# A change to a kernel

A Trainium2 kernel in raw Bass. Each change is traced through the code before it is run; then its result is given, and at the end why.

## The inputs

From the reference program:

~~~python
D_MODEL = 1024
BATCH = 1
SEQ = 256
DEPTH = 1
HEAD_DIM = 64
N_HEADS_MOBA = 8
N_HEADS_SB = 8
MOBA_WIDTH = N_HEADS_MOBA * HEAD_DIM
SB_WIDTH = N_HEADS_SB * HEAD_DIM
N_BRANCHES = 2
IN_WIDTH = 3 * MOBA_WIDTH + 3 * SB_WIDTH + N_BRANCHES * D_MODEL
MOBA_BLOCK = 256
MOBA_TOPK = 3
MOBA_Q_CHUNK = 16
SB_Q_BLOCK = 128
D_FF = 2816
CONV_WIDTH = 3
REL_BUCKETS = 32
REL_MAX_DIST = 128
NORM_EPS = 1e-6
NEG_INF = -1e30
DEPTH_2 = 2
GRID_W = 64
CTX_LEN = 256
EPS = 1e-6
A_WIDTH = D_MODEL // 2
A_CONV_W = 31
B_GROUPS = 4
B_WIDTH = D_MODEL // 2
B_GROUP_DIM = B_WIDTH // B_GROUPS
C_WIDTH = D_MODEL // 2
C_CONV_W = 3
N_Q_HEADS = (D_MODEL // 2) // HEAD_DIM
N_KV_HEADS = max(N_Q_HEADS // 4, 1)
Q_GROUP = N_Q_HEADS // N_KV_HEADS
ATT_WIDTH = N_Q_HEADS * HEAD_DIM
KV_WIDTH = N_KV_HEADS * HEAD_DIM
WINDOW = 128
BLOCK = 128
ROPE_BASE = 10000.0
NEG_INF_2 = -1e30
EVEN_IN = 3 * A_WIDTH + 2 * B_WIDTH
EVEN_MIX = A_WIDTH + B_WIDTH
ODD_MIX = C_WIDTH + ATT_WIDTH
def setup_inputs(seed=0):
    out = dict(first_inputs(seed))
    for name, value in second_inputs(seed + 1).items():
        if name != "x":
            out[name + "_2"] = value
    return out
def setup_inputs(seed=0):
    import zlib
    import numpy as np
    out = dict(_drawn_inputs(seed))
    spreads = {}
    factors = {'b_conv': 4.628,
     'ctx_2': 16.248,
     'c_ctx_2': 7.575,
     'e_norm_2': 8.0,
     'e_b_mod_2': 5.238,
     'e_a_conv_b_2': 8.0,
     'e_a_ln_g_2': 8.0,
     'e_a_ln_b_2': 8.0,
     'e_a_pw_b_2': 8.0,
     'o_norm_2': 7.673,
     'o_b_mod_2': 3.637,
     'o_sink_2': 8.0,
     'final_norm_2': 8.43}
    for name, (base, spread) in spreads.items():
        noise = np.random.default_rng([zlib.crc32(name.encode()), seed]).standard_normal(out[name].shape)
        drawn = base * np.exp(spread * noise) if base else spread * noise
        out[name] = __import__('jax').numpy.asarray(drawn.astype(out[name].dtype))
    for name, factor in factors.items():
        out[name] = (out[name] * factor).astype(out[name].dtype)
    return out
~~~

## The kernel

This version passes the check below. Parts that the changes do not touch are left out, as marked.

~~~python
import numpy as np
from contextlib import ExitStack
import concourse.bass as bass
from concourse import mybir
F32 = mybir.dt.float32
F32R = mybir.dt.float32r
BF16 = mybir.dt.bfloat16
ALU = mybir.AluOpType
ACT = mybir.ActivationFunctionType
AX_X = mybir.AxisListType.X
P = 128
T = 256
D = 1024
KT = D // P
HD = 64
NH = 8
FF_STEPS = 11
CHUNK = 2048
RAW = 4
SPL = 3
EPS = 1e-6
# ... lines 22 to 24 left out
LIN_QKV, LIN_GATE, LIN_BR, LIN_OUT, LIN_FFN = 0, 12, 20, 24, 28
LIN_EIN = LIN_FFN + 3 * FF_STEPS
# ... lines 27 to 30 left out
N_LIN = LIN_OOUT + 4
# ... lines 32 to 34 left out
LIN_OPEN = 1
ADA_SC_M, ADA_SH_M, ADA_GT_M, ADA_SH_F, ADA_SC_F, ADA_GT_F = 0, 4, 8, 12, 16, 20
E_SC, E_SH, E_GT, O_SC, O_SH, O_GT = 24, 28, 32, 36, 40, 44
CONV_W = 31
CONV_VECTOR = {2: [(0, 0, 13)], 3: [(0, 13, 25)], 4: [(0, 25, 31), (2, 0, 4)], 5: [(2, 4, 16)], 6: [(2, 16, 28)],
               7: [(2, 28, 31), (3, 0, 14)], 8: [(3, 14, 31)]}
# ... lines 41 to 46 stand in the diff
    for j in range(LIN_BR + 3):
        order += [("lin", j)] if j else []
        n = int(j % 3 == 2) if j < LIN_GATE else 0 if j == LIN_GATE else 2 if j < LIN_BR - 1 else 1
# ... lines 50 to 62 stand in the diff
        m += n
        order += [("lin", j)]
    assert m == N_MOD
    return order
ORDER = stream_order()
RAW_OF_LIN = [0] * N_LIN
RAW_OF_MOD = [0] * N_MOD
for _r, (_kind, _n) in enumerate(ORDER):
    (RAW_OF_LIN if _kind == "lin" else RAW_OF_MOD)[_n] = _r
# ... lines 72 to 75 left out
VEC = {}
_at = 0
for _n, _s in VEC_SIZES:
    VEC[_n] = _at
    _at += _s
N_VEC = _at
C0 = {"ident": 0, "ones": 128}
# ... lines 83 to 88 left out
def build(nc, xs_d, cond_d, vec_d, rel_d, w_d, fw_d, c0_d, c1_d, c2_d, c3_d, diff_d, out_d):
    ctx = ExitStack()
    with ctx:
# ... lines 92 to 94 left out
        def sem(name):
            if name not in sems:
                sems[name] = ctx.enter_context(nc.semaphore(name))
            return sems[name]
# ... lines 99 to 101 left out
        h_hi = sb("h_hi", [P, KT, 2 * T], F32R)
        h_lo = sb("h_lo", [P, KT, 2 * T], F32R)
        g_hi = sb("g_hi", [P, 2, T], F32R)
        g_lo = sb("g_lo", [P, 2, T], F32R)
        xs = sb("xs", [P, KT, 2 * T])
        vec = sb("vec", [P, N_VEC])
        c0 = sb("c0", [P, N_C0])
        modv = sb("modv", [P, 4 * N_MOD])
        coef = sb("coef", [P, 48])
        small = sb("small", [P, 64])
# ... lines 112 to 116 left out
        arena = sb("arena", [P, 10496])
        att = sb("att", [P, 7 * 384])
        rstd = sb("rstd", [P, 2 * T])
        bank = [ctx.enter_context(nc.psum_tensor(f"bank{i}", [P, 512], F32)) for i in range(4)]
        wide = ctx.enter_context(nc.psum_tensor("wide", [P, 4, 512], F32))
        proj = arena[:, 0:6144].rearrange("p (c n) -> p c n", n=512)
        gate = arena[:, 6144:10240]
        cond_ada = gate[:, 3072:4096]
        onehot = gate[0:33, 2048:2432]
        urow = gate[0:8, 2432:2816]
# ... lines 127 to 132 stand in the diff
        past, bound = consts[:, 384:768], consts[:, 768:1152]
        prob, sb_t, sb_r, sb_e = (att[:, 384 * i:384 * (i + 1)] for i in range(4))
        pt = [att[:, 384 * 4:384 * 5], att[:, 384 * 5:384 * 6]]
        aw = att[:, 384 * 6:384 * 7]
        mix = arena[:, 0:2048]
# ... lines 138 to 144 stand in the diff
        fw = consts[:, 1024:1536]
        fold = consts[:, 1024:2048].rearrange("p (g c n) -> p g c n", g=4, c=2)
        UW = T + 30
        u_pad = arena[:, 0:4 * 2 * UW].rearrange("p (t s n) -> p t s n", t=4, s=2)
        b_val = arena[:, 2304:4352].rearrange("p (t n) -> p t n", n=512)
        sgate = arena[:, 4352:8448].rearrange("p (t n) -> p t n", n=512)
        conv = arena[:, 8448:10496].rearrange("p (t n) -> p t n", n=512)
        ln_tmp = arena[:, 0:2048].rearrange("p (t n) -> p t n", n=512)
        glu = arena[:, 4352:5376].rearrange("p (t n) -> p t n", n=512)
# ... lines 154 to 171 left out
        def col(name, i):
            return vec[:, bass.ds(VEC[name] + i, 1)]
        def modc(m, t, v=0):
            return modv[:, mod_col(m, t, v):mod_col(m, t, v) + 1]
        def shift_col(base, k, v=0):
# ... lines 177 to 183 left out
        def halves(b):
            return b[:, 0:T], b[:, T:2 * T]
        def mod_row(base, v):
# ... lines 187 to 212 stand in the diff
            return slice(s * T, (s + 1) * T), 2 * i + t
        block = ctx.enter_context(nc.Block())
        @block.sync
        def _(sp):
            def load(r, slot, freed=None):
                if freed is not None:
                    sp.wait_ge(sem("lo_done" if freed[0] == "lin" else "mod_done"), freed[1] + 1)
                src = w_d[bass.ds(r, 1), :, :].rearrange("a p n -> (a p) n")
                sp.dma_start(raw[:, slot, :], src).then_inc(sem(f"arrived{slot}"), 16)
            for r in range(MOD_FIRST + 4):
                load(r, r % RAW, ORDER[r - RAW] if r >= RAW else None)
            sp.wait_ge(sem("mod_done"), MOD_FIRST)
# ... lines 225 to 239 stand in the diff
                sp.dma_start(out_d[:, 2 * q:2 * q + 2, :], xs[:, 2 * q:2 * q + 2, 0:T]).then_inc(sem("stored"), 16)
            sp.wait_ge(sem("stored"), 64)
        @block.gpsimd
        def _(pool):
            pool.memset(zeros[:, :], 0.0).then_inc(sem("zeros_set"), 1)
            for h in range(NH):
                pool.wait_ge(sem("sb_ln"), h + 1)
                pool.wait_ge(sem("sb_relu"), h + 1)
                nc.gpsimd.tensor_tensor(sb_r, sb_r, sb_t, ALU.add).then_inc(sem("sb_sum"), 1)
                pool.wait_ge(sem("sb_sum"), h + 1)
                nc.gpsimd.tensor_tensor(sb_r, sb_r, past, ALU.mult).then_inc(sem("sb_kept"), 1)
            def product(c):
                pool.wait_ge(sem("gelu_done"), c + 1)
# ... lines 253 to 262 stand in the diff
            n = 0
            for t in (1, 3):
                pool.wait_ge(sem("conv_opened"), 1 if t == 1 else 2)
                for k in range(1, CONV_W):
# ... lines 267 to 272 left out
                    nc.gpsimd.tensor_tensor(acc, acc, prod, ALU.add).then_inc(sem("prod_used"), 1)
                    n += 1
            for g in range(4):
                pool.wait_ge(sem("y_b_raw"), g + 1)
                pool.wait_ge(sem("ein_evac"), 10)
                nc.gpsimd.tensor_tensor(y_b[:, g, :], y_b[:, g, :], sgate[:, 4 + g, :], ALU.mult).then_inc(sem("y_b"), 1)
        @block.scalar
        def _(act):
            me = Steps(act, "act_steps")
            act.dma_start(cond_ada, bass.AP(cond_d.tensor, 0, [[0, P], [1, D]])).then_inc(sem("cond_ada_loaded"), 16)
            act.dma_start(rel[0:32, :], rel_d).then_inc(sem("rel_loaded"), 16)
            act.dma_start(onehot, c1_d[0:33, 1152:1536]).then_inc(sem("rel_loaded"), 16)
            act.dma_start(xs[:, :, 0:T], xs_d[:, :, 0:T]).then_inc(sem("x_loaded"), 16)
            act.dma_start(c0[:, :], c0_d).then_inc(sem("c0_loaded"), 16)
            act.dma_start(vec[:, :], vec_d).then_inc(sem("vec_loaded"), 16)
            def split(j, slot=None, rslot=None, arrived=None):
                if isinstance(j, int):
                    if j >= N_LIN:
                        return
                    r = RAW_OF_LIN[j]
                    slot, rslot, arrived = j % SPL, r % RAW, 16 * (r // RAW + 1)
                act.wait_ge(sem(f"arrived{rslot}"), arrived)
                if not isinstance(j, int) or j >= SPL:
                    act.wait_ge(sem("lin_done"), LIN_OPEN + j - (SPL - 1))
                nc.scalar.copy(w_hi[:, slot, :], raw[:, rslot, :]).then_inc(sem("hi_done"), 1)
# ... lines 298 to 304 left out
            def square(name, k):
                s = NORMS[name][1]
                nc.scalar.activation(square_tmp(name)[:, k, :], xs[:, k, s * T:(s + 1) * T],
                                     ACT.Square).then_inc(sem(f"sq_{name}"), 1)
            def rstd_of(name):
                n, s = NORMS[name][:2]
                act.wait_ge(sem("sumsq"), n + 1)
# ... lines 312 to 314 left out
                nc.scalar.activation(out, out, ACT.Exp, scale=-0.5).then_inc(sem("rstd_ready"), 1)
            def shift_hi(name):
                n, s, _, (sh, v), before = NORMS[name]
                for k in range(KT):
                    act.wait_ge(sem("normed"), before + k + 1)
                    nc.scalar.activation(h_hi[:, k, s * T:(s + 1) * T], norm_tmp[:, k, :], ACT.Identity,
                                         bias=shift_col(sh, k, v), scale=1.0).then_inc(sem("norm_hi"), 1)
            eps_col = small[:, 63:64]
            eps2_col = small[:, 59:60]
            EPS_AP = eps_col
# ... lines 325 to 351 left out
                    act.wait_ge(sem("lin_done"), LIN_OPEN + j + 1)
# ... lines 353 to 357 left out
            for h in range(NH + 1):
# ... lines 359 to 400 left out
                if h < NH:
                    act.wait_ge(sem("lin_done"), LIN_OPEN + j + 1)
                    nc.scalar.copy(gate[:, 512 * h:512 * (h + 1)], bank[j % 2][:, :]).then_inc(sem("gate_evac"), 1)
            act.wait_ge(sem("pv_done"), NH)
            nc.scalar.copy(h_hi[:, 3::4, T:2 * T], wide[:, 3, :].rearrange("p (a n) -> p a n", a=2)).then_inc(sem("att_hi"), 1)
# ... lines 406 to 426 left out
            for i in range(4):
                split(LIN_OUT + i + 2)
                for k in range(2 * i, 2 * i + 2):
                    act.wait_ge(sem("out_evac"), k + 1)
                    square("ffn", k)
            rstd_of("ffn")
            shift_hi("ffn")
            rstd_of("even_ctx")
            def conv_first(which, dst, c, src=None):
                for t in range(2):
# ... lines 437 to 484 stand in the diff
            nc.scalar.copy(fold[:, :, 1, :], bank[1][:, :].rearrange("p (g n) -> p g n", g=4)).then_inc(sem("fold_ready"), 1)
            def chunk_banks(i):
                b = 2 * (i % 2)
                return wide[:, b:b + 2, :]
            def fourier_evac(g):
                for s in range(2):
# ... lines 491 to 493 left out
                    nc.scalar.copy(four[s], bank[2 * s][:, :]).then_inc(sem("four_ready"), 1)
            def fourier_out(g):
                act.wait_ge(sem("four_b"), g + 1)
                nc.scalar.copy(y_b[:, g, :], bank[1][:, :]).then_inc(sem("y_b_raw"), 1)
            n_prod = 0
            for i in range(10):
                split(LIN_EIN + i + 2)
                for t, k0, k1 in CONV_SCALAR.get(i, ()):
                    act.wait_ge(sem("glu_done"), 1 if t == 1 else 2)
                    act.wait_ge(sem("pads_set"), 2)
                    for k in range(k0, k1):
                        acc, src = conv_part(t, k, "scalar")
                        if k == 0:
                            nc.scalar.activation(acc, src, ACT.Identity, bias=col("a_conv_b", t),
                                                 scale=col("a_conv_w", t)).then_inc(sem("conv_opened"), 1)
# ... lines 509 to 513 left out
                        nc.scalar.activation(prod, src, ACT.Copy,
                                             scale=col("a_conv_w", 4 * k + t)).then_inc(sem("prod_ready"), 1)
                        n_prod += 1
                act.wait_ge(sem("lin_done"), LIN_OPEN + LIN_EIN + i + 1)
# ... lines 518 to 529 left out
                ins.then_inc(sem("ein_evac"), 1)
# ... lines 531 to 545 left out
            for t in range(5):
                if t < 4:
                    act.wait_ge(sem("ln_scaled"), t + 1)
                    me.mark(nc.scalar.activation(conv[:, t, :], conv[:, t, :], ACT.Silu, bias=col("ln_b", t),
                                                 scale=col("ln_g", t)))
# ... lines 551 to 558 left out
            act.wait_ge(sem("lin_done"), LIN_OPEN + LIN_PW + 1)
# ... lines 560 to 584 left out
                act.wait_ge(sem("lin_done"), LIN_OPEN + j + 1)
# ... lines 586 to 602 left out
                act.wait_ge(sem("lin_done"), LIN_OPEN + LIN_OIN + 3 + c + 1)
# ... lines 604 to 646 left out
            for k in range(KT):
                act.wait_ge(sem("oout_evac"), k + 1)
                square("last", k)
                nc.scalar.activation(last_x[:, k, :], xs[:, k, 0:T], ACT.Copy,
                                     scale=col("final_norm", k)).then_inc(sem("last_scaled"), 1)
            rstd_of("last")
        @block.vector
        def _(dve):
            me = Steps(dve, "dve_steps")
            def mod(m, rslot, arrived, j, slot, both=None):
                if both is None:
                    both = E_SC <= m < O_GT
                    vecs = ((0, cond_ada),) if m < E_SC else ((0, cond[:, 0, :]), (1, cond[:, 1, :]))[:1 + both]
                else:
                    vecs = ((0, cond[:, 0, :]), (1, cond[:, 1, :])) if both else ((0, cond_ada),)
                dve.wait_ge(sem(f"arrived{rslot}"), arrived)
                if not isinstance(j, int) or j >= SPL:
                    dve.wait_ge(sem("lin_done"), LIN_OPEN + j - (SPL - 1))
                if not isinstance(m, int) or m:
                    dve.wait_ge(sem("mod_done"), m)
                for v, c in vecs:
                    if v:
                        me.mark(last)
                        me.wait()
                    for t in range(2):
                        last = nc.vector.scalar_tensor_tensor(
                            w_lo[:, slot, D * t:D * (t + 1)], raw[:, rslot, D * t:D * (t + 1)], 1.0, c, ALU.mult, ALU.mult,
                            accum_out=modv[:, bass.ds(4 * m + 2 * t + v, 1)])
                last.then_inc(sem("mod_done"), 1)
# ... lines 676 to 684 left out
            def split(j, slot=None, rslot=None, mod_before=None, done=0):
                if isinstance(j, int):
                    if j >= N_LIN:
                        return
                    slot, rslot = j % SPL, RAW_OF_LIN[j] % RAW
                if isinstance(j, int):
                    for mod_before in mods_before(j)[done:]:
                        mod_static(mod_before, j)
                    mod_before = (mods_before(j) or [None])[-1]
                if mod_before is not None:
                    dve.wait_ge(sem("mod_done"), mod_before + 1)
                dve.wait_ge(sem("hi_done"), j + 1)
                nc.vector.tensor_tensor(w_lo[:, slot, :], raw[:, rslot, :], w_hi[:, slot, :].bitcast(F32),
                                        ALU.subtract).then_inc(sem("lo_done"), 1)
            def coefficients(at, gain, scale_cols):
                nc.vector.scalar_tensor_tensor(coef[:, at:at + 8], scale_cols, 1.0, vec[:, VEC[gain]:VEC[gain] + 8],
                                               ALU.add, ALU.mult).then_inc(sem("coef_ready"), 1)
            batches = []
            def mod_bias(m0, m1):
# ... lines 704 to 706 left out
                dst, bias = modv[:, a:b], vec[:, VEC["mod_bias"] + a:VEC["mod_bias"] + b]
                if one:
                    dst, bias = (z.rearrange("p (c v) -> p c v", v=2)[:, :, 0] for z in (dst, bias))
# ... lines 710 to 716 left out
                dve.wait_ge(sem("rstd_ready"), n + 1)
                dve.wait_ge(sem("coef_ready"), coefs_before)
# ... lines 719 to 722 left out
                                                       ALU.mult, ALU.mult).then_inc(sem("normed"), 1)
# ... lines 724 to 787 left out
            for i in range(4):
                split(LIN_BR + i + 2)
                n, two = i // 2, i % 2
                dve.wait_ge(sem("lin_done"), LIN_OPEN + LIN_BR + i + 1)
# ... lines 792 to 798 left out
                else:
                    if n:
                        dve.wait_ge(sem("mixed"), n)
                    nc.vector.tensor_tensor(mix2, src, g, ALU.mult).then_inc(sem("br_evac"), 1)
                    dve.wait_ge(sem("br_evac"), i + 1)
                    nc.vector.tensor_tensor(m, m, mix2, ALU.add).then_inc(sem("mixed"), 1)
                    dve.wait_ge(sem("mixed_hi"), n + 1)
                    nc.vector.tensor_tensor(h_lo[:, 4 * n:4 * n + 4, 0:T], m.rearrange("p (k n) -> p k n", n=T),
                                            h_hi[:, 4 * n:4 * n + 4, 0:T].bitcast(F32),
                                            ALU.subtract).then_inc(sem("mixed_lo"), 1)
            for i in range(4):
                split(LIN_OUT + i + 2)
                if i < 3:
                    dve.wait_ge(sem("lin_done"), LIN_OPEN + LIN_OUT + i + 1)
                for t in range(2):
# ... lines 814 to 816 left out
                    if k == 7:
                        dve.wait_ge(sem("lin_done"), LIN_OPEN + LIN_OUT + 4)
                    src = halves(bank[i % 2])[t] if k < 7 else bank[0][:, 0:T]
                    nc.vector.scalar_tensor_tensor(xs[:, k, 0:T], src, shift_col(ADA_GT_M, k),
                                                   xs[:, k, 0:T], ALU.mult, ALU.add).then_inc(sem("out_evac"), 1)
            norm("ffn", 2)
            def conv_taps(which, dst, c, src=None):
                src = src or bank[which]
                dve.wait_ge(sem("tap2"), 4 * c + 2 * which + 2)
                for t in range(2):
                    tile = 2 * c + t + (22 if which else 0)
                    me.mark(nc.vector.scalar_tensor_tensor(dst[:, t, 1:T], src[:, t * T:(t + 1) * T - 1],
                                                           col("w_conv", 44 + tile), dst[:, t, 1:T], ALU.mult, ALU.add))
                me.wait()
                for t in range(2):
                    tile = 2 * c + t + (22 if which else 0)
                    ins = nc.vector.scalar_tensor_tensor(dst[:, t, 2:T], src[:, t * T:(t + 1) * T - 2],
                                                         col("w_conv", tile), dst[:, t, 2:T], ALU.mult, ALU.add)
# ... lines 835 to 860 stand in the diff
            for k in range(KT):
                if k % 2 == 0:
                    if k < 6:
                        dve.wait_ge(sem("down_bank"), k // 2 + 1)
                    else:
                        dve.wait_ge(sem("lin_done"), LIN_OPEN + LIN_EIN)
# ... lines 867 to 883 stand in the diff
                if i in (2, 4):
                    dve.wait_ge(sem("ein_evac"), i)
                    dst = u_pad[:, i - 2:i, :, 15:15 + T]
                    nc.vector.tensor_tensor(dst, dst, glu.rearrange("p t (s n) -> p t s n", s=2),
                                            ALU.mult).then_inc(sem("glu_done"), 1)
                for t, k0, k1 in CONV_VECTOR.get(i, ()):
# ... lines 890 to 901 left out
            for t in range(4):
                nc.vector.scalar_tensor_tensor(conv[:, t, :], bank[2][:, :], -1.0 / 512, conv[:, t, :],
                                               ALU.mult, ALU.add).then_inc(sem("centered"), 1)
            dve.wait_ge(sem("ln_rstd"), 1)
            for t in range(6):
                if t < 4:
                    nc.vector.tensor_tensor(conv[:, t, :], conv[:, t, :], rstd[:, :], ALU.mult).then_inc(sem("ln_scaled"), 1)
                if t >= 2:
                    dve.wait_ge(sem("u_hi"), t - 1)
                    nc.vector.tensor_tensor(h_lo[:, t - 2, :], conv[:, t - 2, :], h_hi[:, t - 2, :].bitcast(F32),
                                            ALU.subtract).then_inc(sem("u_lo"), 1)
            for t in range(4):
                if t < 3:
                    dve.wait_ge(sem("pw_tile"), t + 1)
                else:
                    dve.wait_ge(sem("lin_done"), LIN_OPEN + LIN_PW + 1)
# ... lines 918 to 935 left out
                    dve.wait_ge(sem("lin_done"), LIN_OPEN + LIN_EOUT + i + 1)
# ... lines 937 to 947 left out
            dve.wait_ge(sem("lin_done"), LIN_OPEN + LIN_EOUT + 4)
# ... lines 949 to 990 left out
                    dve.wait_ge(sem("lin_done"), LIN_OPEN + LIN_OIN + 3 + c + 1)
# ... lines 992 to 1040 left out
                    dve.wait_ge(sem("lin_done"), LIN_OPEN + LIN_OOUT + i + 1)
# ... lines 1042 to 1046 left out
                        dve.wait_ge(sem("lin_done"), LIN_OPEN + LIN_OOUT + 4)
# ... lines 1048 to 1052 left out
            dve.wait_ge(sem("rstd_ready"), 7)
# ... lines 1054 to 1057 left out
        def _(pe):
            mm = nc.tensor.matmul
            ident, ones = c0[:, 0:P], c0[:, P:2 * P]
            def triple(out, w, x, start, stop, skip=False):
                for n, (a, b) in enumerate(((0, 0), (0, 1), (1, 0))):
                    last = mm(out, w[a], x[b], start=start and n == 0, stop=stop and n == 2, skip_group_check=skip)
                return last
            def whl(slot, a, n):
                return w_hi[:, slot, a:a + n], w_lo[:, slot, a:a + n]
            def hhl(k, a, n):
                return h_hi[:, k, a:a + n], h_lo[:, k, a:a + n]
            def features(j, slot, outs, a, n, order=None, ready=None):
                pe.wait_ge(sem("lo_done"), j + 1)
                order = order or [(k, k) for k in range(KT)]
                for m in range(2):
                    for i, (k, hk) in enumerate(order):
                        if ready and m == 0:
                            ready(hk)
                        last = triple(outs[m], whl(slot, 256 * k + P * m, P), hhl(hk, a, n), i == 0, i == KT - 1)
                last.then_inc(sem("lin_done"), 1)
            def tokens(j, slot, outs, a):
                pe.wait_ge(sem("lo_done"), j + 1)
# ... lines 1080 to 1082 left out
                last.then_inc(sem("lin_done"), 1)
# ... lines 1084 to 1089 left out
                        last.then_inc(sem("lin_done"), LIN_OPEN)
                    if k == KT - 1:
                        last.then_inc(sem("sumsq"), 1)
            def staggered(j, first, second, ready):
                pe.wait_ge(sem("lo_done"), j + 2)
# ... lines 1095 to 1101 left out
                                last.then_inc(sem("lin_done"), 1)
                for k in range(KT):
                    last = triple(second[1], whl((j + 1) % SPL, 256 * k + P, P), hhl(k, 0, T), k == 0, k == KT - 1)
                last.then_inc(sem("lin_done"), 1)
            def tile_ready(name):
                return lambda k: pe.wait_ge(sem("norm_lo"), NORMS[name][4] + k + 1)
# ... lines 1108 to 1186 left out
                pe.wait_ge(sem("lo_done"), j + 1)
# ... lines 1188 to 1195 left out
                last.then_inc(sem("lin_done"), 1)
            pe.wait_ge(sem("gate_evac"), 8)
            for half in range(2):
                pe.wait_ge(sem("mixed_lo"), half + 1)
                for i in range(2):
                    j = LIN_OUT + i
                    if not half:
                        pe.wait_ge(sem("lo_done"), j + 1)
# ... lines 1204 to 1207 left out
                    if half:
                        last.then_inc(sem("lin_done"), 1)
            for i in (2, 3):
# ... lines 1211 to 1216 left out
                pe.wait_ge(sem("lo_done"), j + 1)
                for m in range(2):
                    if m:
                        pe.wait_ge(sem("out_evac"), 6)
                    for k in range(KT):
                        last = triple(bank[1 - m][:, 0:T], whl(j % SPL, 256 * k + P * m, P), hhl(k, 0, T), k == 0, k == KT - 1)
                    last.then_inc(sem("lin_done" if m else "out_half"), 1)
            sum_squares("ffn", (4, 5))
            sum_squares("even_ctx", range(4))
            sum_squares("ffn", (6, 7))
            sum_squares("even_ctx", range(4, KT))
            pe.wait_ge(sem("zeros_set"), 1)
            for b in range(4):
                mm(wide[:, b, :], zeros[:, 0:P], zeros[:, :], start=True, stop=False, skip_group_check=True)
# ... lines 1231 to 1250 stand in the diff
            for m in range(KT):
                for k in range(2):
                    last = triple(wide[:, m // 2, (m % 2) * T:(m % 2 + 1) * T], whl(j % SPL, 1024 * k + P * m, P),
# ... lines 1254 to 1264 stand in the diff
            def fourier_a(g):
                if g:
                    pe.wait_ge(sem("four_ready"), 2 * g)
                else:
                    pe.wait_ge(sem("fold_ready"), 2)
                    pe.wait_ge(sem("ein_evac"), 6)
# ... lines 1271 to 1275 left out
            def fourier_b(g):
# ... lines 1277 to 1279 left out
                for s in range(2):
                    for q, (part, table) in enumerate(((0, cos_l), (1, sin_l))):
                        for lt in range(2):
# ... lines 1283 to 1305 stand in the diff
                    fourier_a(i - 6)
            fourier_b(3)
            pe.wait_ge(sem("four_ready"), 8)
            for n, t in enumerate((0, 2, 1, 3)):
# ... lines 1310 to 1319 left out
            pe.wait_ge(sem("lo_done"), LIN_PW + 1)
            pe.wait_ge(sem("ein_evac"), 10)
            for m in range(4):
# ... lines 1323 to 1326 left out
                last.then_inc(sem("pw_tile" if m < 3 else "lin_done"), 1)
            order = [(k, (k + 4) % KT) for k in range(KT)]
# ... lines 1329 to 1336 left out
            pe.wait_ge(sem("lo_done"), j + 1)
# ... lines 1338 to 1355 left out
            pe.wait_ge(sem("lo_done"), j + 1)
# ... lines 1357 to 1360 left out
                        tile_ready("odd_ctx")(k)
# ... lines 1362 to 1366 left out
            last.then_inc(sem("lin_done"), 1)
            pe.wait_ge(sem("q_raw"), 3)
            pe.wait_ge(sem("rstd_ready"), 6)
# ... lines 1370 to 1376 left out
                    pe.wait_ge(sem("lo_done"), j + 1)
# ... lines 1378 to 1387 left out
                    last.then_inc(sem("lin_done"), 1)
# ... lines 1389 to 1449 left out
                pe.wait_ge(sem("lo_done"), LIN_OOUT + i + 1)
# ... lines 1451 to 1455 left out
                last.then_inc(sem("lin_done"), 1)
# ... lines 1457 to 1460 left out
            pe.wait_ge(sem("lo_done"), j + 1)
# ... lines 1462 to 1466 left out
                last.then_inc(sem("lin_done" if m else "oout_half"), 1)
                sum_squares("last", range(6) if m == 0 else (6, 7))
def shape_constants():
    f = np.float32
    i, j = np.meshgrid(np.arange(P), np.arange(P), indexing="ij")
    c0 = np.concatenate([np.eye(P), np.ones((P, P))], 1).astype(f)
# ... lines 1473 to 1490 left out
    scale = 1.0 / np.sqrt(T * P)
# ... lines 1492 to 1525 left out
def kernel(**inputs):
# ... lines 1527 to 1530 left out
    xs = np.concatenate([x.T.reshape(8, P, T), cx.T.reshape(8, P, T)], 2).transpose(1, 0, 2)
    wi = a["w_in"][0]
    part = [wi[:, 512 * i:512 * (i + 1)] for i in range(6)] + [wi[:, 3072:]]
    lin = []
    for b in (0, 3):
        for n in range(3):
            lin += k8(part[b + n])
    lin += k8(part[6])
    bm, bs = k4(a["w_br_moba"][0]), k4(a["w_br_sb"][0])
    lin += [bm[0], bs[0], bm[1], bs[1]]
# ... lines 1541 to 1550 stand in the diff
    lin += k4(a["e_a_pw_w_2"][0])
    lin += k8(a["e_w_out_2"][0])
    oi = a["o_w_in_2"][0]
    heads = [0, 4, 1, 5, 2, 6, 3, 7]
    hperm = np.concatenate([np.arange(HD * h, HD * (h + 1)) for h in heads])
    cb, cc, cxx, cg = (k8(oi[:, 512 * i:512 * (i + 1)]) for i in range(4))
    q, kv, og = oi[:, 2048:2560][:, hperm], oi[:, 2560:2816], oi[:, 2816:3328][:, hperm]
    lin += k8(q) + k8(kv) + [cc[0], cxx[0], cc[1], cxx[1]] + cb + cg + k8(og)
# ... lines 1559 to 1563 left out
    mod = sc_m + sh_m + gt_m + sh_f + sc_f + gt_f
# ... lines 1565 to 1571 left out
    bias = [ba[D:2 * D], ba[:D], ba[2 * D:3 * D], ba[3 * D:4 * D], ba[4 * D:5 * D], ba[5 * D:]]
    for b in (a["e_b_mod_2"][0], a["o_b_mod_2"][0]):
        bias += [b[D:2 * D], b[:D], b[2 * D:]]
    bias = np.repeat(tiles(np.concatenate(bias)), 2, axis=1)
    sink = np.broadcast_to(a["o_sink_2"][0][None, :], (P, 8))
    vec = np.concatenate([bias, tiles(a["g_mix"][0]), tiles(a["g_ffn"][0]), tiles(a["g_final"]),
# ... lines 1578 to 1583 left out
    c0, c1, c2, c3 = shape_constants()
# ... lines 1585 to 1594 left out
~~~

## The check

Each version is built for the chip and then run in the instruction-level simulator with its race detector on. The run must end, and the outputs must be finite and agree with the reference within bounds. A version can fail by a data race, a semaphore race, a deadlock, NaN or inf, wrong values, a read of memory that it has not written, or a refusal by the build. The simulator fills memory that was never written with NaN and refuses most reads of bytes that still belong to an earlier tile.

## Change 1, to the kernel above

~~~diff
--- before.py
+++ after.py
@@ -41,6 +41,10 @@
 CONV_SCALAR = {2: [(1, 0, 7)], 3: [(1, 7, 14)], 4: [(1, 14, 21)], 5: [(1, 21, 28)], 6: [(1, 28, 31), (3, 0, 6)],
                7: [(3, 6, 17)], 8: [(3, 17, 28)], 9: [(3, 28, 31)]}
 PRODS = 3
+def ffn_up(c):
+    return LIN_FFN + (0 if c == 0 else 3 * c - 1 if c < FF_STEPS - 1 else 28)
+def ffn_down(c):
+    return LIN_FFN + (4 + 3 * c if c < FF_STEPS - 3 else 22 + c)
 def stream_order():
     order = [("lin", 0)] + [("mod", m) for m in range(MOD_FIRST)]
     m = MOD_FIRST
@@ -50,13 +54,10 @@
         order += [("mod", m + k) for k in range(n)]
         m += n
     order += [("lin", j) for j in range(LIN_BR + 3, LIN_FFN + 1)]
-    order += [("mod", m), ("lin", LIN_FFN + 1)]
-    m += 1
-    for i in range(FF_STEPS - 1):
-        j = LIN_FFN + 2 + 3 * i
-        order += [("lin", j), ("lin", j + 1), ("mod", m), ("lin", j + 2)]
-        m += 1
-    order += [("lin", LIN_EIN - 1)]
+    for j in range(LIN_FFN + 1, LIN_EIN):
+        n = int(j == LIN_FFN + 1 or j in [ffn_down(c) for c in range(FF_STEPS - 3)] or j in (ffn_up(10) + 1, ffn_down(10)))
+        order += [("mod", m + k) for k in range(n)] + [("lin", j)]
+        m += n
     for j in range(LIN_EIN, N_LIN):
         n = int(LIN_EIN + 2 <= j < LIN_EIN + 4 or LIN_EOUT < j < LIN_EOUT + 4 or LIN_OIN + 4 <= j < LIN_OIN + 8)
         order += [("mod", m + k) for k in range(n)]
@@ -127,6 +128,7 @@
         norm_tmp = att[:, 0:2048].rearrange("p (k n) -> p k n", n=T)
         gain_sq = arena[:, 4096:6144].rearrange("p (k n) -> p k n", n=T)
         rstd2 = arena[:, 6144:6400]
+        gain_col = small[:, 48:56]
         TREV = 3
         trev = consts[:, 1152:1152 + TREV * T].rearrange("p (h n) -> p h n", n=T)
         anti8, tri8, all8 = (consts[:, P * i:P * (i + 1)] for i in range(3))
@@ -138,7 +140,12 @@
         mix2 = arena[:, 2048:3072]
         cv = arena[:, 3072:3584].rearrange("p (t n) -> p t n", n=T)
         cg = arena[:, 3584:4096].rearrange("p (t n) -> p t n", n=T)
+        gain_rows = arena[:, 6400:7424].rearrange("p (k n) -> p k n", n=P)
         last_x = gain_sq
+        def ffn_g(c):
+            if c == FF_STEPS - 2:
+                return h_hi[:, 0:2, T:2 * T], h_lo[:, 0:2, T:2 * T]
+            return g_hi[:, :, :], g_lo[:, :, :]
         cos_l = consts[:, 0:512].rearrange("p (l n) -> p l n", n=T)
         sin_l = consts[:, 512:1024].rearrange("p (l n) -> p l n", n=T)
         dft_d = att[:, 2048:2304]
@@ -187,26 +194,20 @@
             return modv[:, 4 * base:4 * base + 16].rearrange("p (k v) -> p k v", v=2)[:, :, v]
         class Steps:
             def __init__(self, eng, name):
-                self.eng, self.sem, self.base, self.off = eng, sem(name), 0, 0
+                self.eng, self.sem, self.base = eng, sem(name), 0
             def mark(self, ins):
                 self.base += 1
                 ins.then_inc(self.sem, 1)
             def value(self):
-                return self.off + self.base
+                return self.base
             def wait(self):
                 self.eng.wait_ge(self.sem, self.value())
-            def enter(self, i, per):
-                self.off, self.per, self.start = i * per, per, self.base
-            def leave(self, count):
-                assert self.base - self.start == self.per, (self.base, self.start, self.per)
-                self.base = self.start + self.per * count
-                self.off = 0
         NORMS = {"mix": (0, 0, 0, (ADA_SH_M, 0), 0), "ffn": (1, 0, 8, (ADA_SH_F, 0), 8),
                  "even_ctx": (2, 1, 24, (E_SH, 1), 24), "even_x": (3, 0, 16, (E_SH, 0), 16),
                  "odd_x": (4, 0, 32, (O_SH, 0), 32), "odd_ctx": (5, 1, 40, (O_SH, 1), 40),
                  "last": (6, 0, None, None, None)}
         def square_tmp(name):
-            return gain_sq if name in ("even_ctx", "odd_ctx") else norm_tmp
+            return gain_sq if name in ("even_x", "even_ctx", "odd_ctx") else norm_tmp
         def eout_evacuated(k, s):
             return 2 * k + s + 1 if k < 6 else 7 + k + 2 * s
         def eout_k(i, t, s):
@@ -225,15 +226,7 @@
             with sp.Fori(0, LIN_GATE // 3) as i:
                 for n in range(4):
                     load(4 * i + MOD_FIRST + 4 + n, n, ("lin", 3 * i + n) if n < 3 else ("mod", i + MOD_FIRST))
-            r0 = RAW_OF_LIN[LIN_FFN]
-            for r in range(RAW_OF_LIN[LIN_GATE] + 4, r0 + 3):
-                load(r, r % RAW, ORDER[r - RAW])
-            with sp.Fori(0, FF_STEPS - 1) as i:
-                for n, (kind, first, step) in enumerate((("lin", LIN_FFN - 1, 3), ("lin", LIN_FFN, 3),
-                                                         ("mod", E_SH, 1), ("lin", LIN_FFN + 1, 3))):
-                    load(4 * i + r0 + 3 + n, (r0 + 3 + n) % RAW, (kind, step * i + first))
-            r1 = r0 + 3 + 4 * (FF_STEPS - 1)
-            for r in range(r1, len(ORDER)):
+            for r in range(RAW_OF_LIN[LIN_GATE] + 4, len(ORDER)):
                 load(r, r % RAW, ORDER[r - RAW])
             for q in range(4):
                 sp.wait_ge(sem("last_done"), 2 * (q + 1))
@@ -253,10 +246,10 @@
                 pool.wait_ge(sem("value_conv"), c + 1)
                 nc.gpsimd.tensor_tensor(cv, cv, cg, ALU.mult).then_inc(sem("ffn_mult"), 1)
                 pool.wait_ge(sem("g_hi_done"), c + 1)
-                nc.gpsimd.tensor_tensor(g_lo[:, :, :], cv, g_hi[:, :, :].bitcast(F32), ALU.subtract).then_inc(sem("g_lo_done"), 1)
-            product(0)
-            with pool.Fori(0, FF_STEPS - 1) as i:
-                product(i + 1)
+                hi, lo = ffn_g(c)
+                nc.gpsimd.tensor_tensor(lo, cv, hi.bitcast(F32), ALU.subtract).then_inc(sem("g_lo_done"), 1)
+            for c in range(FF_STEPS):
+                product(c)
             pool.wait_ge(sem("ffn_down_evac"), 8)
             pool.memset(u_pad[:, :, :, 0:15], 0.0).then_inc(sem("pads_set"), 1)
             pool.memset(u_pad[:, :, :, 15 + T:UW], 0.0).then_inc(sem("pads_set"), 1)
@@ -437,48 +430,52 @@
                     tile = 2 * c + t + (22 if which else 0)
                     nc.scalar.activation(dst[:, t, :], (src or bank[which])[:, t * T:(t + 1) * T], ACT.Identity,
                                          bias=col("b_conv", tile), scale=col("w_conv", 88 + tile)).then_inc(sem("tap2"), 1)
-            split(LIN_FFN + 2)
-            act.wait_ge(sem("lin_done"), LIN_OPEN + LIN_FFN + 1)
-            conv_first(0, cv, 0, bank[2])
-            split(LIN_FFN + 3)
-            act.wait_ge(sem("lin_done"), LIN_OPEN + LIN_FFN + 2)
-            conv_first(1, cg, 0)
-            act.wait_ge(sem("gate_conv"), 1)
-            nc.scalar.activation(cg, cg, ACT.Gelu_apprx_tanh).then_inc(sem("gelu_done"), 1)
-            act.wait_ge(sem("ffn_mult"), 1)
-            nc.scalar.copy(g_hi[:, :, :], cv).then_inc(sem("g_hi_done"), 1)
-            j0, r0 = LIN_FFN + 2, RAW_OF_LIN[LIN_FFN + 2]
-            with act.Fori(0, FF_STEPS - 1) as i:
-                j = 3 * i + j0
-                split(j + 2, (j0 + 2) % SPL, (r0 + 3) % RAW, 16 * i + 16 * ((r0 + 3) // RAW + 1))
+            def value_part(c):
+                j = ffn_up(c)
+                split(j + 2)
                 act.wait_ge(sem("lin_done"), LIN_OPEN + j + 1)
-                act.wait_ge(sem("g_lo_done"), i + 1)
-                conv_first(0, cv, i + 1)
-                split(j + 3, (j0 + 3) % SPL, (r0 + 4) % RAW, 16 * i + 16 * ((r0 + 4) // RAW + 1))
-                act.wait_ge(sem("lin_done"), LIN_OPEN + j + 2)
-                conv_first(1, cg, i + 1)
-                split(j + 4, (j0 + 4) % SPL, (r0 + 5) % RAW, 16 * i + 16 * ((r0 + 5) // RAW + 1))
-                act.wait_ge(sem("gate_conv"), i + 2)
+                if c:
+                    act.wait_ge(sem("g_lo_done"), c)
+                conv_first(0, cv, c, bank[2] if c == 0 else None)
+            def gate_part(c):
+                j = ffn_up(c) + 1
+                split(j + 2)
+                act.wait_ge(sem("lin_done"), LIN_OPEN + j + 1)
+                conv_first(1, cg, c)
+            def product_hi(c):
+                act.wait_ge(sem("gate_conv"), c + 1)
                 nc.scalar.activation(cg, cg, ACT.Gelu_apprx_tanh).then_inc(sem("gelu_done"), 1)
-                act.wait_ge(sem("ffn_mult"), i + 2)
-                act.wait_ge(sem("lin_done"), LIN_OPEN + j + 3)
-                nc.scalar.copy(g_hi[:, :, :], cv).then_inc(sem("g_hi_done"), 1)
-            split(LIN_EIN + 1)
+                act.wait_ge(sem("ffn_mult"), c + 1)
+                if 0 < c < FF_STEPS - 2:
+                    act.wait_ge(sem("lin_done"), LIN_OPEN + ffn_down(c - 1) + 1)
+                elif c == FF_STEPS - 1:
+                    act.wait_ge(sem("lin_done"), LIN_OPEN + ffn_down(c - 2) + 1)
+                nc.scalar.copy(ffn_g(c)[0], cv).then_inc(sem("g_hi_done"), 1)
+            act.wait_ge(sem("gain_col"), 2)
+            for k in range(KT):
+                nc.scalar.activation(gain_rows[:, k, :], c0[:, C0["ones"]:C0["ones"] + P], ACT.Copy,
+                                     scale=gain_col[:, k:k + 1]).then_inc(sem("gain_rows"), 1)
+            for c in range(FF_STEPS):
+                value_part(c)
+                gate_part(c)
+                if 0 < c < FF_STEPS - 2 or c == FF_STEPS - 1:
+                    split(ffn_down(c - 1 if c < FF_STEPS - 2 else c - 2) + 2)
+                product_hi(c)
+            split(ffn_down(FF_STEPS - 2) + 2)
+            split(ffn_down(FF_STEPS - 1) + 2)
             load_ln_exp()
             for k in range(KT):
                 act.wait_ge(sem("ffn_down_evac"), k + 1)
-                nc.scalar.activation(norm_tmp[:, k, :], xs[:, k, 0:T], ACT.Square).then_inc(sem("sq_even_x"), 1)
-                nc.scalar.activation(gain_sq[:, k, :], xs[:, k, 0:T], ACT.Square,
-                                     scale=col("g_final", k)).then_inc(sem("sq_even_x"), 1)
+                square("even_x", k)
             act.wait_ge(sem("sumsq"), 4)
-            nc.scalar.activation(rstd[:, 0:T], bank[2][:, 0:T], ACT.Ln, bias=EPS_AP,
-                                 scale=1.0 / D).then_inc(sem("sumsq_read"), 1)
-            act.wait_ge(sem("both_sums"), 1)
-            me.mark(nc.scalar.activation(rstd2, rstd2, ACT.Ln, bias=eps2_col, scale=1.0 / D))
+            me.mark(nc.scalar.activation(rstd2, bank[3][:, 0:T], ACT.Ln, bias=eps2_col, scale=1.0 / D))
             me.wait()
-            me.mark(nc.scalar.activation(rstd2, rstd2, ACT.Exp, scale=-0.5))
-            nc.scalar.activation(rstd[:, 0:T], rstd[:, 0:T], ACT.Exp, scale=-0.5).then_inc(sem("rstd_ready"), 1)
+            nc.scalar.activation(rstd2, rstd2, ACT.Exp, scale=-0.5).then_inc(sem("rstd_ready"), 1)
             shift_hi("even_x")
+            act.wait_ge(sem("final_sum"), 1)
+            me.mark(nc.scalar.activation(rstd[:, 0:T], bank[2][:, 0:T], ACT.Ln, bias=EPS_AP, scale=1.0 / D))
+            me.wait()
+            nc.scalar.activation(rstd[:, 0:T], rstd[:, 0:T], ACT.Exp, scale=-0.5).then_inc(sem("final_rstd"), 1)
             shift_hi("even_ctx")
             act.wait_ge(sem("fold_done"), 1)
             nc.scalar.copy(fold[:, :, 0, :], bank[0][:, :].rearrange("p (g n) -> p g n", g=4)).then_inc(sem("fold_ready"), 1)
@@ -835,26 +832,23 @@
                     if t == 0:
                         me.mark(ins)
                 ins.then_inc(sem("gate_conv" if which else "value_conv"), 1)
-            split(LIN_FFN + 2)
-            conv_taps(0, cv, 0, bank[2])
-            split(LIN_FFN + 3)
-            conv_taps(1, cg, 0)
-            j0, r0 = LIN_FFN + 2, RAW_OF_LIN[LIN_FFN + 2]
-            with dve.Fori(0, FF_STEPS - 1) as i:
-                me.enter(i, 7)
-                j = 3 * i + j0
-                mod(i + E_SH + 1, (r0 + 2) % RAW, 16 * i + 16 * ((r0 + 2) // RAW + 1), j + 2, (j0 + 2) % SPL, True)
-                split(j + 2, (j0 + 2) % SPL, (r0 + 3) % RAW, i + E_SH + 1)
-                conv_taps(0, cv, i + 1)
-                split(j + 3, (j0 + 3) % SPL, (r0 + 4) % RAW)
-                conv_taps(1, cg, i + 1)
-                split(j + 4, (j0 + 4) % SPL, (r0 + 5) % RAW)
-            me.leave(FF_STEPS - 1)
+            nc.vector.tensor_tensor(gain_col, vec[:, VEC["g_final"]:VEC["g_final"] + 8], vec[:, VEC["g_final"]:VEC["g_final"] + 8],
+                                    ALU.mult).then_inc(sem("gain_col"), 1)
+            dve.wait_ge(sem("gain_col"), 1)
+            nc.vector.tensor_scalar(gain_col, gain_col, EPS, None, ALU.add).then_inc(sem("gain_col"), 1)
+            for c in range(FF_STEPS):
+                split(ffn_up(c) + 2)
+                conv_taps(0, cv, c, bank[2] if c == 0 else None)
+                split(ffn_up(c) + 3)
+                conv_taps(1, cg, c)
+                if 0 < c < FF_STEPS - 2 or c == FF_STEPS - 1:
+                    split(ffn_down(c - 1 if c < FF_STEPS - 2 else c - 2) + 2)
+            split(ffn_down(FF_STEPS - 2) + 2)
             mod_bias(20, 24)
             mod_bias(24, 36)
             coefficients(16, "e_norm", mod_row(E_SC, 0))
             coefficients(24, "e_norm", mod_row(E_SC, 1))
-            split(LIN_EIN + 1)
+            split(ffn_down(FF_STEPS - 1) + 2)
             dve.wait_ge(sem("coef_ready"), 3)
             nc.vector.tensor_tensor(coef[:, 16:24], coef[:, 16:24], vec[:, VEC["g_final"]:VEC["g_final"] + 8],
                                     ALU.mult).then_inc(sem("coef_ready"), 1)
@@ -867,17 +861,13 @@
                 nc.vector.scalar_tensor_tensor(xs[:, k, 0:T], wide[:, k // 2, (k % 2) * T:(k % 2 + 1) * T],
                                                shift_col(ADA_GT_F, k), xs[:, k, 0:T], ALU.mult,
                                                ALU.add).then_inc(sem("ffn_down_evac"), 1)
-            dve.wait_ge(sem("sumsq"), 4)
-            me.mark(nc.vector.tensor_copy(rstd2, bank[3][:, 0:T]))
-            me.wait()
-            dve.wait_ge(sem("sumsq_read"), 1)
-            nc.vector.scalar_tensor_tensor(rstd2, bank[2][:, 0:T], EPS, rstd2, ALU.mult, ALU.add).then_inc(sem("both_sums"), 1)
             norm("even_x", 5, rstd_of=rstd2)
             norm("even_ctx", 5)
             taps = 0
             for i in range(10):
                 split(LIN_EIN + i + 2)
                 if i == 0:
+                    dve.wait_ge(sem("final_rstd"), 1)
                     for k in range(KT):
                         nc.vector.scalar_tensor_tensor(xs[:, k, 0:T], xs[:, k, 0:T], col("g_final", k), rstd[:, 0:T],
                                                        ALU.mult, ALU.mult).then_inc(sem("final_scaled"), 1)
@@ -1231,20 +1221,26 @@
             def down(j, slot, c):
                 pe.wait_ge(sem("lo_done"), j + 1)
                 pe.wait_ge(sem("g_lo_done"), c + 1)
+                hi, lo = ffn_g(c)
                 for k in range(2):
                     for m in range(KT):
                         last = triple(wide[:, m // 2, (m % 2) * T:(m % 2 + 1) * T], whl(slot, 1024 * k + P * m, P),
-                                      (g_hi[:, k, :], g_lo[:, k, :]), False, True, skip=True)
+                                      (hi[:, k, :], lo[:, k, :]), False, True, skip=True)
                 last.then_inc(sem("lin_done"), 1)
             staggered(LIN_FFN, halves(bank[2]), halves(bank[1]), tile_ready("ffn"))
-            j0, r0 = LIN_FFN + 2, RAW_OF_LIN[LIN_FFN + 2]
-            with pe.Fori(0, FF_STEPS - 1) as i:
-                j = 3 * i + j0
-                pe.wait_ge(sem("value_conv"), i + 1)
-                features(j, j0 % SPL, halves(bank[0]), 0, T)
-                pe.wait_ge(sem("gate_conv"), i + 1)
-                features(j + 1, (j0 + 1) % SPL, halves(bank[1]), 0, T)
-                down(j + 2, (j0 + 2) % SPL, i)
+            def up(c):
+                j = ffn_up(c)
+                if c > 1:
+                    pe.wait_ge(sem("value_conv"), c)
+                features(j, j % SPL, halves(bank[0]), 0, T)
+                pe.wait_ge(sem("gate_conv"), c)
+                features(j + 1, (j + 1) % SPL, halves(bank[1]), 0, T)
+            for c in range(1, FF_STEPS):
+                up(c)
+                if c < FF_STEPS - 2:
+                    down(ffn_down(c - 1), ffn_down(c - 1) % SPL, c - 1)
+            for c in (FF_STEPS - 3, FF_STEPS - 2):
+                down(ffn_down(c), ffn_down(c) % SPL, c)
             j = LIN_EIN - 1
             pe.wait_ge(sem("lo_done"), j + 1)
             pe.wait_ge(sem("g_lo_done"), FF_STEPS)
@@ -1254,11 +1250,14 @@
                                   (g_hi[:, k, :], g_lo[:, k, :]), False, True, skip=True)
                 if m % 2:
                     last.then_inc(sem("down_bank" if m < KT - 1 else "lin_done"), 1)
+                for k in {5: (0, 1), 7: range(2, KT)}.get(m, ()):
+                    pe.wait_ge(sem("gain_rows"), KT)
+                    pe.wait_ge(sem("sq_even_x"), k + 1)
+                    last = mm(bank[3][:, 0:T], gain_rows[:, k, :], gain_sq[:, k, :], start=(k == 0), stop=(k == KT - 1))
+            last.then_inc(sem("sumsq"), 1)
             for k in range(KT):
-                pe.wait_ge(sem("sq_even_x"), 2 * k + 2)
-                mm(bank[2][:, 0:T], ones, norm_tmp[:, k, :], start=(k == 0), stop=(k == KT - 1))
-                last = mm(bank[3][:, 0:T], ones, gain_sq[:, k, :], start=(k == 0), stop=(k == KT - 1))
-            last.then_inc(sem("sumsq"), 1)
+                last = mm(bank[2][:, 0:T], ones, gain_sq[:, k, :], start=(k == 0), stop=(k == KT - 1))
+            last.then_inc(sem("final_sum"), 1)
             pe.wait_ge(sem("c2_loaded"), 48)
             mm(bank[0][:, :], dft_d[:, 0:P], fw, start=True, stop=True)
             mm(bank[1][:, :], dft_d[:, P:2 * P], fw, start=True, stop=True).then_inc(sem("fold_done"), 1)
@@ -1283,23 +1282,27 @@
                             last = mm(bank[1][:, s * T:(s + 1) * T], four[s][:, lt * T + part * P:lt * T + (part + 1) * P],
                                       table[:, lt, :], start=(q == 0 and lt == 0), stop=(q == 1 and lt == 1))
                 last.then_inc(sem("four_b"), 1)
-            for i in range(10):
+            def ein_part(i, k, s):
+                for m in range(2):
+                    last = triple(wide[:, 2 * (i % 2) + m, s * T:(s + 1) * T], whl((LIN_EIN + i) % SPL, 256 * k + P * m, P),
+                                  hhl(k, s * T, T), k == 0, k == KT - 1)
+                return last
+            pe.wait_ge(sem("lo_done"), LIN_EIN + 2)
+            for k in range(KT):
+                tile_ready("even_x")(k)
+                for i in range(2):
+                    ein_part(i, k, 0)
+            for i in range(2):
+                for k in range(KT):
+                    if i == 0:
+                        tile_ready("even_ctx")(k)
+                    last = ein_part(i, k, 1)
+                last.then_inc(sem("lin_done"), 1)
+            for i in range(2, 10):
                 j = LIN_EIN + i
                 b = 2 * (i % 2)
-                if i >= 2:
-                    pe.wait_ge(sem("ein_evac"), i - 1)
-                if i:
-                    features(j, j % SPL, (wide[:, b, :], wide[:, b + 1, :]), 0, 2 * T)
-                else:
-                    pe.wait_ge(sem("lo_done"), j + 1)
-                    for s, ready in enumerate((tile_ready("even_x"), tile_ready("even_ctx"))):
-                        for m in range(2):
-                            for k in range(KT):
-                                if m == 0:
-                                    ready(k)
-                                last = triple(wide[:, m, s * T:(s + 1) * T], whl(j % SPL, 256 * k + P * m, P),
-                                              hhl(k, s * T, T), k == 0, k == KT - 1)
-                    last.then_inc(sem("lin_done"), 1)
+                pe.wait_ge(sem("ein_evac"), i - 1)
+                features(j, j % SPL, (wide[:, b, :], wide[:, b + 1, :]), 0, 2 * T)
                 if i >= 7:
                     fourier_b(i - 7)
                 if i >= 6:
@@ -1541,10 +1544,10 @@
     lin += k8(a["w_out"][0])
     up = a["w_up"][0]
     uv, ug, dn = k8(up[:, :2816]), k8(up[:, 2816:]), k2(a["w_down"][0])
-    lin += [uv[0], ug[0]]
-    for i in range(10):
-        lin += [uv[i + 1], ug[i + 1], dn[i]]
-    lin += [dn[10]]
+    ffn = {}
+    for c in range(FF_STEPS):
+        ffn[ffn_up(c)], ffn[ffn_up(c) + 1], ffn[ffn_down(c)] = uv[c], ug[c], dn[c]
+    lin += [ffn[LIN_FFN + n] for n in range(3 * FF_STEPS)]
     ei = a["e_w_in_2"][0]
     av, ag, at, bv, bg = (k8(ei[:, 512 * i:512 * (i + 1)]) for i in range(5))
     lin += [av[0], ag[0], av[1], ag[1]] + bv + at + bg
~~~

### Trace

1. Hunks in order.
 - `ffn_up`, `ffn_down`: new lin numbering.
 - `stream_order`: new places for the last two of 11 mods.
 - `gain_col` = small 48:56; `gain_rows` = arena 6400:7424; `ffn_g` puts chunk 9 in h_hi/h_lo[:, 0:2, T:2T].
 - `Steps` loses enter/leave. `square_tmp` sends even_x to gain_sq.
 - SP, pool, ACT, DVE and PE FFN loops are unrolled.
 - ACT even_x: `rstd2` straight from bank 3, `rstd` from bank 2 after `final_sum`.
 - DVE: gain_col added, sum combination removed, wait on `final_rstd`.
 - PE: `up`/`down` reordered, sums moved into the last down, `ein_part` for i = 0, 1.
 - Host: weights stored through the same functions.

2. Numbering, relative to LIN_FFN. Ups: c=0 gives 0,1; c=1 gives 2,3; c=2 gives 5,6; c=8 gives 23,24; c=9 gives 26,27; c=10 gives 28,29. Downs: c=0..7 give 4,7,...,25; then 30,31,32. All 33 numbers appear once, so the host dictionary is complete. The PE issues 0,1 | 2,3,4 | 5,6,7 | ... | 23,24,25 | 26,27 | 28,29 | 30 | 31 | 32, ascending, as `lin_done` counting needs.

3. Mods: the old order had 1+10. The new one has one at 1, eight at 4..25, one at 29, one at 32: eleven. They are m = 28..38, all inside `E_SC <= m < O_GT`, so both cond vectors apply as before. `mod_bias(24, 36)` needs m up to 35, which sits before lin 22. The SP loads are static, each freed by `ORDER[r - RAW]`. `mods_before` and `mod_static` are left out.

4. Do the ACT splits run in sequence? Before: up to LIN_OUT+5 = FFN+1. c=0: 2,3. c=1: 4,5, then 6. c=8: 25,26,27. c=9: 28,29 with no third. c=10: 30,31,32. Then 33, 34 (EIN, EIN+1). DVE gives the same list through `ffn_up(c) + 2`, `+ 3` and the down terms. `hi_done` and `lo_done` stay aligned.

5. Deadlock at the tail? ACT c=8: split 27 needs lin 24, then the g_hi copy waits for lin 25, whose down(7) needs g_lo_done 8, already produced. c=9: split 28 needs lin 25; lin 26 needs value_conv 9; lin 27 needs gate_conv 9; chunk 9's copy waits for no lin. c=10: split 30 needs 27, 31 needs 28, 32 needs 29, all ahead of PE's down(8). The copy waits for lin 30, which needs lo_done for 30 and g_lo_done 9. Splits 33 and 34 need 30 and 31; down(9) needs g_lo_done 10. Final down needs lo_done 33 and g_lo_done 11. No cycle appears.

6. Is g_hi/g_lo free at each write? c=1 waits for down(0), c=8 for down(7), c=10 for down(8) by `ffn_down(c - 2)`. The pool writes lo only after `g_hi_done`, so it inherits that order.

7. Is h[:, 0:2, T:2T] free for chunk 9? The earlier context-half contents were operands of pre-FFN matmuls, done by the `lin_done` counts ACT has passed. FFN features read `hhl(k, 0, T)` only. Could `cond`, whose definition is left out, live there? Mods 39 and 40 run at EIN+2 and EIN+3, after even_ctx has overwritten this half, and the passing kernel works, so it does not. The next writer is `shift_hi("even_ctx")` on ACT; ACT's split of EIN+1 already waited for lin 31, which is down(9). DVE gets the same through `hi_done`.

8. `up(1)` drops its value_conv wait. Bank 0's last evacuation is out_evac 8, and `sum_squares("ffn", (6, 7))` presumably waits for the squares made from it. If even_ctx's sum were in bank 0, its ACT read comes before `split(FFN+2)`, whose w_hi feeds lin 2 through `lo_done`. Chunk 0's value is in bank 2, untouched by up(1). From c=2, value_conv c covers the reader of bank 0; the gate always waits for gate_conv c on bank 1.

9. cv and cg: ACT waits for g_lo_done c before rewriting cv; cg's pool reader is covered by ffn_mult in product_hi(c-1). tap2 reaches 4c+2, then 4c+4, matching `conv_taps`.

10. gain_col: DVE writes g², waits for 1, adds EPS and reaches 2. ACT waits for 2, then writes rows `ones * gain_col[k]`. The known small columns 59 and 63 do not overlap 48:56; other uses of small are left out. Arena 6400:7424 was the branch gate; its DVE reads precede gain_col. The c0 ones are reached through PE's earlier sums, which ACT has awaited. ACT.Copy with a column scale is legal here, as in the conv products.

11. Mathematics: the matmul gives Σ(g²+EPS)x² in every output row. The old value was Σ(gx)² + EPS·Σx². They are equal, with the same Ln bias and 1/D. Rounding EPS into g² costs only fp32 dust.

12. Sums inside the last down: after m=5, k=0,1 need squares 1 and 2, hence evacuations 1 and 2, hence down_bank 1, issued at m=1. After m=7, `lin_done` is incremented first, so DVE's k=6,7 can run; then k=2..7 follow. The shadowed k is reset by the inner loop. The group is in bank 3, outside wide, so its start clears nothing of the down accumulators. By the Trainium skill's PSUM page the clear covers one bank.

13. Afterwards PE writes bank 2 while ACT reads bank 3: different banks. sumsq is 4, and rstd_ready becomes 4 after rstd2's Exp, which even_x needs. Does final_sum still find its squares? gain_sq overlaps glu and sgate, but those are written after EIN's lin_done, later in PE order. norm_tmp is no longer a sum operand. `final_rstd` guards DVE's scaling of xs. ACT waits between Ln and Exp in both pairs.

14. `ein_part`: s=0 for i=0,1 keeps four groups open in wide banks 0..3, one per bank. s=1 starts in the same banks after those groups have ended; start clears bits, not data, so columns 0:T survive. PE has waited for sq_even_x 8, hence all down evacuations. i=0 ends with lin_done, and its evacuation uses banks 0,1 while PE works on 2,3. i=2 waits for ein_evac 1, which frees banks 0,1.

15. The removed `enter`/`leave` have no printed caller left; left-out loops cannot be checked. Old `sumsq_read` and `both_sums` have no printed waiter left.

16. Nothing found fails. The riskiest access is chunk 9 in the context half of h, closed by the split of EIN+1 waiting for lin 31. Small columns 48:56 and left-out helpers remain as residual doubt. The forecast is a pass.

Verdict before the run: it passes the check (chance of passing: 88 in 100).

### Result

The version passed the check. It also gave the right result on a Trainium2 chip.

## Why change 1 passed

A near version failed with a data race:

~~~text
RaceCondition: Single-core race (core 0)
WRITE(att) without proper synchronization with prior op READ(att) which is PE instruction #3110, but this WRITE is only synchronized with PE instructions through #3109.
Prior Instruction I-6798 :  PE Matmult out=[dt.float32@bank2_set:[[512, 128], [1, 256]]] in=[dt.float32@att_set:[[2688, 128], [1, 256]], dt.float32@c0_set+128:[[256, 128], [1, 128]]] start_tensor_calc=True stop_tensor_calc=False tile_size=(128, 128) tile_position=(0, 0) 
[cut]
~~~

From that version to this one:

~~~diff
--- before.py
+++ after.py
@@ -208,5 +208,5 @@
                  "last": (6, 0, None, None, None)}
         def square_tmp(name):
-            return gain_sq if name in ("even_ctx", "odd_ctx") else norm_tmp
+            return gain_sq if name in ("even_x", "even_ctx", "odd_ctx") else norm_tmp
         def eout_evacuated(k, s):
             return 2 * k + s + 1 if k < 6 else 7 + k + 2 * s
@@ -1254,8 +1254,8 @@
                     pe.wait_ge(sem("gain_rows"), KT)
                     pe.wait_ge(sem("sq_even_x"), k + 1)
-                    last = mm(bank[3][:, 0:T], gain_rows[:, k, :], norm_tmp[:, k, :], start=(k == 0), stop=(k == KT - 1))
+                    last = mm(bank[3][:, 0:T], gain_rows[:, k, :], gain_sq[:, k, :], start=(k == 0), stop=(k == KT - 1))
             last.then_inc(sem("sumsq"), 1)
             for k in range(KT):
-                last = mm(bank[2][:, 0:T], ones, norm_tmp[:, k, :], start=(k == 0), stop=(k == KT - 1))
+                last = mm(bank[2][:, 0:T], ones, gain_sq[:, k, :], start=(k == 0), stop=(k == KT - 1))
             last.then_inc(sem("final_sum"), 1)
             pe.wait_ge(sem("c2_loaded"), 48)
~~~

The easiest place to break is the split of the two sums. `last.then_inc(sem("sumsq"), 1)` now follows only the bank 3 group. ACT waits for `sumsq` 4, computes `rstd2` and raises `rstd_ready`, which releases `norm("even_x", 5, rstd_of=rstd2)` on DVE. The output lines of that norm are left out, but `shift_hi` waits for `normed` and then reads `norm_tmp`, a view of `att`, so the norm rewrites it. Meanwhile PE still runs the bank 2 matmuls that end in `final_sum`, for which the norm does not wait.

`square_tmp` returning `gain_sq` for `even_x`, with `gain_sq[:, k, :]` in both sums, keeps this right: the late matmuls read `arena` 4096:6144, disjoint from `att`. DVE's later scaling of `xs` and ACT's read of bank 2 do wait, for `final_rstd` and `final_sum`.

The near version put the squares in `norm_tmp`. Its message names a PE read of `att` with `c0` ones into bank 2, start true and stop false: the k=0 final-sum matmul. The write was ordered only through #3109, likely the last bank 3 matmul. The writer is not printed; it is likely the first norm write. The kernel before the change also summed `norm_tmp`, but its single `sumsq` increment followed both groups. The deciding rule, that a release must cover every reader of a rewritten buffer, comes from code and message.

The trace in hindsight. The forecast was right. Step 13 decided it with "norm_tmp is no longer a sum operand" and with its check of later writers of `gain_sq`. It never said that DVE's norm rewrites `norm_tmp` after `sumsq` while the bank 2 matmuls run, and step 16 ranked chunk 9 in the context half of h as riskiest instead. Step 8 rested on a "presumably" about the left-out `sum_squares` waits; step 7 only inferred that `cond` does not live in the context half of h; steps 3 and 10 left `mods_before` and other columns of `small` open. The simulator pass and the right chip result settle those doubts for this kernel.

To carry over. When a change moves a semaphore increment ahead of part of the work it used to cover, list every operand the later part still reads and check that nothing released by the early increment rewrites those bytes.
